# Hybrid layer: biased attention, RWKV recurrence, memory cross-attention, gated projections

A Trainium2 kernel in Tile, and a series of changes to it. Each change is traced through the code, then its result is given.

The kernel normalizes 256 tokens of width 2048, multiplies them by column slices of the weights, and feeds three branches whose gated projections are merged, projected and normalized at the end. Weights stream through three `raw` slots and are split into high and low parts for `pe`, while Python generators called lanes issue the attention and recurrence work between the jobs' products. A lane advances by clock ticks at its `yield` statements and by entries in `flags`, and a job's evacuation can run lanes with `force`. In the recurrence, `pairs_lane` prepares one group of two head pairs and `rw_lane` solves its two 128-token chunks. Tile orders reads and writes of tiles and hands out slots, four of them for the `psd` PSUM tag, while `tc.manual_schedule()` keeps the order in which the code issues work.

## The inputs

The reference program's inputs, by name, type and shape:

~~~text
x: float32 [1, 256, 2048]
mem: float32 [1, 256, 2048]
rel_bias: float32 [32, 12]
norm_g: float32 [1, 2048]
mem_norm_g: float32 [1, 2048]
w_in: float32 [1, 2048, 20672]
rw_mu_r: float32 [1, 1536]
rw_mu_k: float32 [1, 1536]
rw_mu_v: float32 [1, 1536]
rw_mu_w: float32 [1, 96]
rw_mu_a: float32 [1, 96]
rw_w0: float32 [1, 1536]
rw_w_decay2: float32 [1, 96, 1536]
rw_a0: float32 [1, 1536]
rw_w_aaa2: float32 [1, 96, 1536]
rw_k_k: float32 [1, 1536]
rw_k_a: float32 [1, 1536]
rw_r_k: float32 [1, 24, 64]
rw_lnx_w: float32 [1, 1536]
rw_lnx_b: float32 [1, 1536]
w_mem_kv: float32 [1, 2048, 2048]
w_proj_a: float32 [1, 1536, 2048]
w_proj_b: float32 [1, 1536, 2048]
w_proj_c: float32 [1, 1024, 2048]
w_out: float32 [1, 2048, 2048]
final_norm_g: float32 [2048]
~~~

## The kernel

This version passes the check below. Parts that the changes do not touch are left out, as marked.

~~~python
import math
from collections import deque
from contextlib import ExitStack
import numpy as np
import concourse.bass as bass
import concourse.tile as tile
from concourse import mybir
from concourse._compat import with_exitstack
FT = mybir.dt.float32
FR = mybir.dt.float32r
AF = mybir.ActivationFunctionType
OP = mybir.AluOpType
AX = mybir.AxisListType
T = 256
D = 2048
HA = 12
BW = 1536
NG = 6
KC = 4
CW = 256
NEG = -1.0e30
DECAY = -math.exp(-0.5)
def bucket_onehot():
    dist = 255 - np.arange(256)
    nf = np.maximum(dist, 16).astype(np.float32)
    large = 16 + (np.log(nf / np.float32(16)) / np.float32(math.log(8.0)) * np.float32(16)).astype(np.int32)
    b = np.where(dist < 16, dist, np.minimum(large, 31))
    return (np.arange(32)[:, None] == b[None, :]).astype(np.float32)
@with_exitstack
def tile_hybrid(ctx: ExitStack, tc: tile.TileContext, x, mem, rel_bias, norm_g, mem_norm_g, w_in,
# ... lines 31 to 34 left out
    const = ctx.enter_context(tc.tile_pool(name="const", bufs=1))
    big = ctx.enter_context(tc.tile_pool(name="big", bufs=1))
    wp = ctx.enter_context(tc.tile_pool(name="wp", bufs=1))
    stat = ctx.enter_context(tc.tile_pool(name="stat", bufs=2))
    psum = ctx.enter_context(tc.tile_pool(name="psum", bufs=1, space=bass.MemoryType.PSUM))
    dram = ctx.enter_context(tc.tile_pool(name="dram", bufs=1, space=bass.MemoryType.DRAM))
    ctx.enter_context(tc.manual_schedule())
    def ps_main():
        return psum.tile([128, 512], FT, name="pm", bufs=4)
    used = [0]
    def ps_side():
        used[0] += 1
        return psum.tile([128, 512], FT, name="psd", bufs=4)
    hT = big.tile([128, 16, 2, 256], FR, name="hT")
    ya = big.tile([128, 12, 256], FT, name="ya")
    yb = big.tile([128, 12, 256], FT, name="yb")
    p0 = ExitStack()
    xp = p0.enter_context(tc.tile_pool(name="xp", bufs=1))
    x_sb = xp.tile([128, 2, D], FT, name="x_sb")
    xv = x[0].rearrange("(t p) d -> p t d", p=128)
    for h in range(2):
        for t in range(2):
            cs = slice(h * D // 2, (h + 1) * D // 2)
            (nc.scalar if t else nc.sync).dma_start(x_sb[:, t, cs], xv[:, t, cs])
    ident = const.tile([128, 128], FT, name="ident")
    pool.memset(ident, 1.0)
    pool.affine_select(ident, ident, pattern=[[1, 128]], compare_op=OP.is_equal, fill=0.0,
                       base=0, channel_multiplier=-1)
    epsc = const.tile([128, 2], FT, name="epsc")
    pool.memset(epsc[:, 0:1], 1e-6)
    pool.memset(epsc[:, 1:2], 64e-5)
    warm = const.tile([128, 1], FT, name="warm")
    def load_sqrt():
        act.activation(warm, epsc[:, 0:1], AF.Sqrt)
    load_sqrt()
    def flat(ap):
        n = 1
        for s in ap.shape:
            n *= s
        return bass.AP(tensor=ap.tensor, offset=ap.offset, ap=[[128, n // 128], [1, 128]])
    PC = {}
    def load_params(which, tag, eng):
        prow = xp.tile([128, 128], FT, name="prow" + tag)
# ... lines 78 to 90 left out
    def turn_params(prow, tag, n=128):
        p = ps_side()
        pe.transpose(p[:, 0:n], prow[0:n], ident[0:n, 0:n])
        par[tag] = const.tile([128, n], FT, name="par" + tag)
        dve.tensor_copy(par[tag], p[:, 0:n])
    def pcol(nm, i, n=128):
        tag, c = PC[nm]
        return par[tag][0:n, c + i:c + i + 1]
# ... lines 99 to 102 left out
    def rsqrt_a(ss, n, scale, eps, tag):
        s = stat.tile([128, n], FT, name="rs_s" + tag)
        act.activation(s, ss, AF.Sqrt, scale=scale, bias=epsc[:, eps:eps + 1])
        v = stat.tile([128, n], FT, name="rs_v" + tag)
        dve.tensor_scalar(v, ss, scale, (1e-6, 64e-5)[eps], op0=OP.mult, op1=OP.add)
        return v, s
    def rsqrt_b(v, s, n, tag):
        r = stat.tile([128, n], FT, name="rs_r" + tag)
        dve.reciprocal(r, s)
        dve.tensor_tensor(s, r, r, OP.mult)
        dve.scalar_tensor_tensor(s, s, -0.5, v, op0=OP.mult, op1=OP.mult)
        dve.scalar_tensor_tensor(r, s, 1.5, r, op0=OP.add, op1=OP.mult)
        return r
# ... lines 116 to 121 left out
        def fin():
            for a in range(2):
                g = pcol(g_nm, k + a)
                act.activation(dst[:, k + a, 0], two(p)[:, a], AF.Copy, scale=g)
            for a in range(2):
                g = pcol(g_nm, k + a)
                dve.scalar_tensor_tensor(dst[:, k + a, 1], two(p)[:, a], g, dst[:, k + a, 0].bitcast(FT),
                                         op0=OP.mult, op1=OP.subtract)
        return fin
    def norm_T(src, g_nm, dst, scr):
        ss = stat.tile([128, 2], FT, name="nt_ss")
        sp = stat.tile([128, 2, 2], FT, name="nt_sp")
        H = D // 2
# ... lines 135 to 145 left out
        for h in range(2):
            cs = slice(h * H, (h + 1) * H)
            act.activation(src[:, 0, cs], src[:, 0, cs], AF.Copy, scale=rstd[:, 0:1])
            dve.tensor_scalar(src[:, 1, cs], src[:, 1, cs], rstd[:, 1:2], None, op0=OP.mult)
        yield 2
        for k in range(0, 16, 2):
            turned(src, g_nm, dst, k)()
            yield 1
    def split(dst, src):
        act.activation(dst[:, :, 0], src, AF.Copy)
        dve.tensor_tensor(dst[:, :, 1], src, dst[:, :, 0].bitcast(FT), OP.subtract)
# ... lines 157 to 159 left out
    def add_lane(gen, rest=0):
        lanes.append([clock[0] + rest, gen, 0])
    def later(rest, fn, *a):
        def g():
            fn(*a)
            yield 1
        add_lane(g(), rest)
    def step(ln):
        try:
            d = next(ln[1])
            d, more = d if isinstance(d, tuple) else (d or 1, 0)
            ln[0], ln[2] = clock[0] + d, more
        except StopIteration:
            lanes.remove(ln)
    def step_lanes():
        clock[0] += 1
        n = used[0]
        due = [ln for ln in lanes if ln[0] <= clock[0]]
        for ln in due:
            if not ln[2]:
                step(ln)
        for ln in due:
            if ln[2] and ln[0] <= clock[0]:
                if used[0] != n or clock[0] >= ln[0] + ln[2]:
                    ln[2] = 0
                    step(ln)
    def force(*keys):
        n = 0
        while not all(k in flags for k in keys):
            step_lanes()
            n += 1
            assert n < 3000, (keys, "stuck")
    def drain():
        n = 0
        while lanes:
            step_lanes()
            n += 1
            assert n < 3000, "stuck"
    def wait(*keys):
        while not all(k in flags for k in keys):
            yield 1
    class Job:
        def __init__(self, w, c0, n, kt, a, evac, mode="fm", m=128, before=None, pre=None, add=dve):
            self.w, self.c0, self.n, self.kt, self.a = w, c0, n, kt, a
            self.evac, self.mode, self.m, self.before, self.pre, self.add = evac, mode, m, before, pre, add
            self.kc = 2 if mode == "wide" else KC
    RAWA, SPA = 3, 3
# ... lines 207 to 209 left out
    def issue_dma(eng=nc.sync):
        i = at["dma"]
        j, c = seq[i]
        raw = wp.tile([128, KC * CW], FT, name="raw", bufs=RAWA)
        r = raw[:, 0:j.kc * j.n].rearrange("p (k n) -> p k n", k=j.kc)
        W = j.w.shape[-1]
        eng.dma_start(r, bass.AP(tensor=j.w.tensor, offset=j.w.offset + c * j.kc * 128 * W + j.c0,
                                     ap=[[W, 128], [128 * W, j.kc], [1, j.n]]))
        raws[i] = r
        at["dma"] += 1
    def issue_split(eng=dve, hold=None):
        i = at["split"]
        j, c = seq[i]
        wt = wp.tile([128, KC * 2 * CW], FR, name="wt", bufs=SPA + 1)
# ... lines 224 to 226 left out
        def low():
            eng.tensor_tensor(w[:, :, 1], r, w[:, :, 0].bitcast(FT), OP.subtract)
        if hold is None:
            low()
        else:
# ... lines 232 to 234 left out
    def prefetch(i, lim):
        while True:
            if at["dma"] < len(seq) and at["dma"] - at["split"] < RAWA:
                issue_dma()
            elif at["split"] < min(at["dma"], i + SPA + 1, lim):
                issue_split()
            else:
                break
    def products(j, ps, f, c, w):
        a = j.a() if callable(j.a) else j.a
        for k in range(j.kc):
# ... lines 246 to 253 left out
            if j.mode == "wide" or j is seq[-1][0]:
                for n, (l, r) in enumerate(((hi, w[:, k, 0]), (hi, w[:, k, 1]), (lo, w[:, k, 0]))):
                    pe.matmul(ps[:, 0:j.n], l, r, start=first and n == 0, stop=last and n == 2)
                continue
            pe.matmul(ps[0:j.m], hi, both, start=first, stop=last, skip_group_check=True)
            pe.matmul(ps[0:j.m, 256:512], lo, top, start=False, stop=last, skip_group_check=True)
    def take(j, ps, f):
        if f == 0:
            j.t = wp.tile([128, 2, 256], FT, name="et")
# ... lines 263 to 276 left out
    def issue_mm(i):
        j, c = seq[i]
        if c == 0:
            if j.before:
                j.before()
            j.ps = [None, None]
        if j.pre:
            j.pre(c)
# ... lines 285 to 307 left out
    def two(p):
        return p.rearrange("p (a t) -> p a t", a=2)
    w_in2, wm2 = w_in[0], w_mem_kv[0]
    QA, KA, VA, ZA = 0, 1536, 3072, 4608
    RB, KB, VB, ZB = 6144, 7680, 9216, 10752
    LW, QC, ZC, GT = 12288, 12480, 13504, 14528
    E = {}
    p1 = ExitStack()
    def open_p1():
        nm = [0]
        rw = p1.enter_context(tc.tile_pool(name="rw", bufs=1))
        E["rw"] = rw
        for k, sh in (("GS", [128, 8, 4, 128]), ("XF", [128, 8, 128]), ("X64", [64, 8, 64]),
                      ("S", [128, 2, 128])):
            E[k] = rw.tile(sh, FT, name=k)
        for k in ("XF", "X64", "S"):
            pool.memset(E[k], 0.0)
        for v in vds:
            for o in (0, 128):
                pool.dma_start(v[0:1, o:o + 128].rearrange("o (q n) -> o q n", q=2), E["S"][0:1, :, 64:128])
        for k in ("lw", "la"):
            E[k] = rw.tile([96, 256], FT, name=k + "_t")
    msk = const.tile([128, 2, 128], FT, name="msk")
    ones = const.tile([128, 1], FT, name="ones")
    vds = [dram.tile([257, 256], FT, name="vd%d" % i) for i in range(2)]
    fd = dram.tile([HA, 385], FT, name="fd")
    fr = dram.tile([HA, 128, 385], FT, name="fr")
    def consts_lane():
        rb = xp.tile([32, HA], FT, name="rb")
        oh = xp.tile([32, 256], FT, name="oh")
        pool.dma_start(rb, rel_bias)
        pool.dma_start(oh, onehot)
        pool.memset(msk, 1.0)
        pool.affine_select(msk[:, 0], msk[:, 0], pattern=[[1, 128]], compare_op=OP.is_gt, fill=0.0,
                           base=0, channel_multiplier=-1)
        pool.affine_select(msk[:, 1], msk[:, 1], pattern=[[1, 128]], compare_op=OP.is_ge, fill=0.0,
                           base=0, channel_multiplier=-1)
        pool.memset(ones, 1.0)
        fb = xp.tile([HA, 385], FT, name="fb")
        pool.memset(fb[:, 256:385], NEG)
        yield 1
        turn_params(prow2, "2")
        for nm in ("a0", "w0", "ka"):
            c = PC[nm][1]
            dve.tensor_scalar(par["2"][:, c:c + 12], par["2"][:, c:c + 12], 0.5, None, op0=OP.mult)
        p = ps_side()
        pe.matmul(p[0:HA, 0:256], rb, oh, start=True, stop=True)
        dve.tensor_copy(fb[:, 0:256], p[0:HA, 0:256])
        nc.scalar.dma_start(fd, fb)
        later(3, spread_rows, 0)
        yield 1
    def spread_rows(g):
        nc.scalar.dma_start(fr[2 * g:2 * g + 2], bass.AP(tensor=fd.tensor, offset=fd.offset + 2 * g * 385,
                                                         ap=[[385, 2], [0, 128], [1, 385]]))
    def shift_lerp(dst, d, mu, done, m=128):
        raw = E["rw"].tile([128, 2, 257], FT, name="lraw")
        pool.memset(raw[0:m, :, 0:1], 0.0)
        def fin():
            for i in range(2):
                dve.scalar_tensor_tensor(dst[i], d[0:m, i], mu[i], raw[0:m, i, 1:257], op0=OP.mult, op1=OP.add)
            done()
        def got():
            pool.tensor_tensor(d[0:m], raw[0:m, :, 0:256], raw[0:m, :, 1:257], OP.subtract)
            later(2, fin)
        return [raw[0:m, i, 1:257] for i in range(2)], got
    def lora_evac(d):
        p0.close()
        open_p1()
        def done():
            act.activation(E["lw"], E["lw"], AF.Tanh)
            flags["lora"] = True
        return shift_lerp([E["lw"], E["la"]], d, [pcol("muw", 0, 96), pcol("mua", 0, 96)], done, m=96)
    St = {}
    def rkv_evac(g, nm, mu):
        def f(d):
            if g:
                force(("rkv_free", g - 1))
            t = E["rw"].tile([128, 2, 256], FT, name=nm)
            St[nm, g] = t
            def done():
                flags[nm, g] = True
            return shift_lerp([t[:, 0], t[:, 1]], d, [pcol(mu, 2 * g), pcol(mu, 2 * g + 1)], done)
        return f
    def v_evac(g):
        def f(ps, t):
            if t == 0:
                if g:
                    force(("rw", g - 2))
                for i in range(2):
                    St["v", g + i] = E["rw"].tile([128, 2, 256], FT, name="vt", bufs=3)
            for i in range(2):
                act.activation(St["v", g + i][:, t], two(ps)[:, i], AF.Copy)
            if t == 1:
                add_lane(v_lane(g), 2)
        return f
    def v_lane(g0):
        for g in (g0, g0 + 1):
            vt = St["v", g]
            sh = E["rw"].tile([128, 2, 256], FT, name="vsh")
            mu = E["rw"].tile([128, 1, 256], FT, name="muv")
            vd = vds[g % 2]
            nc.sync.dma_start(vd[1:257].rearrange("(t p) v -> p t v", p=128), vt)
            pool.dma_start(mu[:, 0], bass.AP(tensor=mu_v.tensor, offset=mu_v.offset + g * 256, ap=[[0, 128], [1, 256]]))
            yield 3
            nc.sync.dma_start(sh, vd[0:256].rearrange("(t p) v -> p t v", p=128))
            yield 3
            pool.tensor_tensor(sh, sh, vt, OP.subtract)
            pool.tensor_tensor(sh, sh, mu.to_broadcast([128, 2, 256]), OP.mult)
            yield 2
            dve.tensor_tensor(vt, vt, sh, OP.add)
            flags["V", g] = True
            yield 1
    def silu_evac(g, nm, free):
        def f(t):
            if g:
                force((free, g - 1))
            z = E["rw"].tile([128, 2, 256], FT, name=nm)
            St[nm, g] = z
            def fin():
                dve.tensor_tensor(z, z, t, OP.mult)
                flags[nm, g] = True
            def got():
                later(2, act.activation, t, z, AF.Sigmoid)
                later(3, fin)
            return [z[:, 0], z[:, 1]], got
        return f
    def keep_evac(nm, g):
        def f(_):
            if g:
                force(("scores", g - 1))
            t = E["rw"].tile([128, 2, 256], FT, name=nm)
            St[nm, g] = t
            return [t[:, 0], t[:, 1]], lambda: later(1, lambda: flags.update({(nm, g): True}))
        return f
    def va_evac(g):
        def f(ps, t):
            if t == 0:
                if g:
                    force(("attn", g - 1))
                for i in range(2):
                    St["va", g + i] = E["rw"].tile([128, 2, 256], FT, name="va", bufs=2)
            for i in range(2):
                act.activation(St["va", g + i][:, t], two(ps)[:, i], AF.Copy)
                if t == 1:
                    flags["va", g + i] = True
        return f
    def pairs_lane(g):
        rw = E["rw"]
        c0 = g * 256
        yield from wait("lora")
        if g:
            yield from wait(("decay_free", g - 1))
        wd = rw.tile([96, 256], FT, name="wd")
        wa = rw.tile([96, 256], FT, name="wa")
        pool.dma_start(wd, w_decay2[0][:, c0:c0 + 256])
        pool.dma_start(wa, w_aaa2[0][:, c0:c0 + 256])
        yield (3, 2) if g else 3
        p = ps_side()
        sg = rw.tile([128, 2, 256], FT, name="sg")
# ... lines 467 to 471 left out
        av = rw.tile([128, 2, 256], FT, name="av")
# ... lines 473 to 477 left out
        ep = rw.tile([128, 2, 2, 129], FT, name="ep")
        en = rw.tile([128, 2, 2, 129], FT, name="en")
# ... lines 480 to 486 left out
        mid = rw.tile([128, 2, 2, 1], FT, name="mid")
        dve.tensor_copy(mid, ep[:, :, :, 64:65])
        dve.tensor_tensor(ep[:, :, :, 0:65], ep[:, :, :, 0:65], mid.to_broadcast([128, 2, 2, 65]), OP.subtract)
        act.activation(en, ep, AF.Exp, scale=-0.5 * DECAY)
        act.activation(ep, ep, AF.Exp, scale=0.5 * DECAY)
        yield 1
        yield from wait(("R", g), ("K", g))
        r, k = St.pop(("R", g)), St.pop(("K", g))
        kk = rw.tile([128, 2, 256], FT, name="kk")
        km = rw.tile([128, 2, 256], FT, name="km")
        for q in range(2):
            pr = 2 * g + q
            act.activation(kk[:, q], k[:, q], AF.Copy, scale=pcol("kk", pr))
            dve.tensor_scalar(km[:, q], av[:, q], -1.0, pcol("ka", pr), op0=OP.add, op1=OP.mult)
        dve.scalar_tensor_tensor(km, km, 1.0, k, op0=OP.add, op1=OP.mult)
        sq = rw.tile([128, 2, 256], FT, name="sg")
        act.activation(sq, kk, AF.Square)
        AR = rw.tile([128, 2, 2, 2, 128], FT, name="AR", bufs=2)
        nb = rw.tile([128, 2, 2, 2], FT, name="nb", bufs=2)
        bs = rw.tile([128, 2, 2, 2], FT, name="bs", bufs=2)
        esc = rw.tile([128, 2], FT, name="esc", bufs=2)
        def c2(t):
            return t.rearrange("p q (c j) -> p q c j", c=2)
        dve.tensor_tensor(AR[:, :, :, 1], c2(r), ep[:, :, :, 1:129], OP.mult)
        yield 1
        for q in range(2):
# ... lines 513 to 515 left out
        if g:
            yield from wait(("gram", g - 1))
        yield 1
        BK = rw.tile([128, 2, 2, 256], FT, name="BK")
        dve.tensor_tensor(BK[:, :, :, 0:128], c2(av), en[:, :, :, 1:129], OP.mult)
        dve.tensor_tensor(BK[:, :, :, 128:256], c2(km), en[:, :, :, 1:129], OP.mult)
        dve.tensor_tensor(esc, ep[:, :, 0, 128], en[:, :, 1, 0], OP.mult)
        flags["decay_free", g] = True
        yield 1
        if g:
            yield from wait(("half_free", g - 1))
        for t, o in ((sq, nb), (r, bs)):
            p = ps_side()
            pv = p.rearrange("p (c q t) -> p c q t", c=2, q=2)
            for c in range(2):
# ... lines 531 to 535 left out
        tok = rw.tile([128, 2, 2, 128], FT, name="tok")
        p = ps_side()
        pv = p.rearrange("p (a q c) -> p a q c", a=2, q=2)
        for a in range(2):
            for q in range(2):
                pe.transpose(pv[:, a, q], BK[:, q, 0, 128 * (1 - a):128 * (2 - a)], ident)
        act.activation(tok[:, :, 0], pv[:, 0], AF.Copy)
        for q in range(2):
            dve.tensor_tensor(tok[:, q, 1].rearrange("p (h v) -> p h v", h=2), pv[:, 1, q].rearrange("p (h v) -> p h v", h=2),
                              nb[:, 0, q].rearrange("p (h o) -> p h o", o=1).to_broadcast([128, 2, 64]), OP.mult)
        flags["rkv_free", g] = True
        add_lane(rw_lane(g, AR, BK, tok, nb, bs, esc))
        yield 1
    def rw_lane(g, AR, BK, tok, nb, bs, esc):
        rw, GS, XF, X64 = (E[k] for k in ("rw", "GS", "XF", "X64"))
        S = E["S"]
        vt = None
        halves = [slice(64 * h, 64 * h + 64) for h in range(2)]
        for c in range(2):
            if g:
                yield from wait((("half_free", "state_free")[c], g - 1))
            for q in range(2):
                pv = [ps_side().rearrange("p (w x t) -> p w x t", w=2, x=2) for h in range(2)]
                for w in range(2):
                    for h, rows in enumerate(halves):
                        pe.matmul(pv[h][:, w].rearrange("p x t -> p (x t)"), BK[rows, q, c, w * 128:(w + 1) * 128],
                                  AR[rows, q, c].rearrange("p x t -> p (x t)"), start=True, stop=True)
                for h in range(2):
                    u = c * 4 + q * 2 + h
                    dve.scalar_tensor_tensor(GS[:, u, 0:2], pv[h][:, 0], nb[:, c, q, h:h + 1], msk, op0=OP.mult, op1=OP.mult)
                    dve.tensor_tensor(GS[:, u, 2:4], pv[h][:, 1], msk, OP.mult)
            yield 1
        flags["gram", g] = True
        def from_v(c):
            W = rw.tile([128, 2, 4, 64], FT, name="W")
            p = ps_side()
            pv = p[:, 0:256].rearrange("p (i v) -> p i v", i=4)
            for q in range(2):
                if c:
                    pe.matmul(p[:, q * 128:q * 128 + 128], AR[:, q, 1, 0], S[:, q], start=True, stop=False,
                              skip_group_check=True)
                for h, rows in enumerate(halves):
                    pe.matmul(pv[:, 2 * q + h], GS[:, c * 4 + 2 * q + h, 2], vt[:, c, 128 * q + 64 * h:128 * q + 64 * h + 64], start=(c == 0), stop=True,
                              skip_group_check=True)
            act.activation(W[:, 0], pv, AF.Copy)
            return W
        d1 = dram.tile([4, 8, 32, 32], FT, name="d1", bufs=2)
        d2 = dram.tile([32, 8, 4, 32], FT, name="d2", bufs=2)
        D4 = [slice(32 * d, 32 * d + 32) for d in range(4)]
        for d, s in enumerate(D4):
            nc.sync.dma_start(d1[d].rearrange("u s t -> s u t"), GS[s, :, 0, s])
        if g:
            yield from wait(("turned", g - 1))
        NB = rw.tile([128, 32, 32], FT, name="NB")
        X = rw.tile([128, 8, 32], FT, name="X")
        tmp = rw.tile([128, 2, 64], FT, name="fs_t")
        pool.memset(X, 0.0)
        for r in range(4):
            pool.memset(X[D4[r]].rearrange("p k c -> p (k c)")[:, r:256:36], 1.0)
        yield 1
        for s in D4:
            nc.sync.dma_start(NB[s], d1.rearrange("d u s t -> (d u) s t"))
        yield 2
        for c in range(31, 0, -1):
            k0 = max(0, (c - 3 + 3) // 4)
            m = 8 - k0
            half = (c // 2, c) if c > 3 else (0, c)
            parts = [half] + ([(0, c // 2)] if c > 3 else [])
            tv = []
            for lo, hi in parts:
                t = tmp[:, len(tv):len(tv) + 1, 0:m * (hi - lo)].rearrange("p o (k n) -> p (o k) n", k=m)
                tv.append(t)
                dve.tensor_tensor(t, X[:, k0:8, c:c + 1].to_broadcast([128, m, hi - lo]),
                                  NB[:, lo:hi, c].rearrange("p (o n) -> p o n", o=1).to_broadcast([128, m, hi - lo]),
                                  OP.mult)
            for t, (lo, hi) in zip(tv, parts):
                dve.tensor_tensor(X[:, k0:8, lo:hi], X[:, k0:8, lo:hi], t, OP.add)
            if c % 3 == 0 and c < 31:
                yield 1
        for r, s in enumerate(D4):
            nc.sync.dma_start(d2[:, :, r], X[s])
        yield 1
        XN = rw.tile([128, 8, 32], FT, name="XN", tag="X")
        XT = rw.tile([128, 8, 32], FT, name="XT")
        for d, s in enumerate(D4):
            nc.sync.dma_start(XN[s], d2[8 * d:8 * d + 8].rearrange("u k r c -> (k r) u c"))
        yield 3
        dve.transpose(XT, XN)
        yield 1
        for s in D4:
            pool.tensor_copy(XF[s, :, s], XT[s])
        Z = rw.tile([128, 8, 32], FT, name="Z", tag="fs_t")
        p = ps_side()
        pv = p[:, 0:256].rearrange("p (u s) -> p u s", u=8)
        for b in (0, 64):
            lo, hi = slice(b, b + 32), slice(b + 32, b + 64)
            for u in range(8):
                pe.matmul(pv[hi, u], GS[lo, u, 0, hi], XN[lo, u], start=True, stop=True,
                          tile_position=(b, b + 32))
        for hi in (slice(32, 64), slice(96, 128)):
            act.activation(Z[hi], pv[hi], AF.Copy)
        for s in D4[0:2]:
            act.activation(X64[s, :, s], XN[s], AF.Copy)
        yield from wait(("V", g))
        vt = St["v", g]
        W = from_v(0)
        yield 1
# ... lines 643 to 654 left out
        Z2 = rw.tile([128, 8, 64], FT, name="Z2", tag="NB")
        p = ps_side()
        pv = p.rearrange("p (u s) -> p u s", u=8)
        for u in range(8):
            pe.matmul(pv[64:128, u], GS[0:64, u, 0, 64:128], X64[:, u], start=True, stop=True)
        act.activation(Z2[64:128], pv[64:128], AF.Copy)
        yield 1
# ... lines 662 to 667 left out
        YT = rw.tile([128, 2, 2, 128], FT, name="YT", tag="NB")
        for c in range(2):
            if c:
                W = from_v(1)
# ... lines 672 to 678 left out
            if c == 0:
                p = ps_side()
                pv = p[:, 0:128].rearrange("p (q v) -> p q v", q=2)
                for q in range(2):
                    for h, rows in enumerate(halves):
                        pe.matmul(pv[rows, q], tok[:, q, 0, rows], vt[:, 0, 128 * q + 64 * h:128 * q + 64 * h + 64], start=True, stop=False)
                        pe.matmul(pv[rows, q], tok[:, q, 1, rows], W[:, 1, q * 2 + h], start=False, stop=True)
                for rows in halves:
                    dve.tensor_tensor(S[rows, :, rows], pv[rows],
                                      esc[rows].rearrange("p (q o) -> p q o", o=1).to_broadcast([64, 2, 64]), OP.mult)
            p = ps_side()
            pv = p[:, 0:256].rearrange("p (q t) -> p q t", q=2)
            for q in range(2):
                if c:
                    pe.matmul(pv[:, q], S[:, q], AR[:, q, 1, 1], start=True, stop=False, skip_group_check=True)
                for h, rows in enumerate(halves):
                    u = c * 4 + 2 * q + h
                    pe.matmul(pv[rows, q], vt[:, c, 128 * q + 64 * h:128 * q + 64 * h + 64], GS[:, u, 3], start=(c == 0), stop=False,
                              skip_group_check=True)
                    pe.matmul(pv[rows, q], W[:, 1, 2 * q + h], GS[:, u, 1], start=False, stop=True,
                              skip_group_check=True)
            act.activation(YT[:, c], pv, AF.Copy)
            if c == 0:
                flags["half_free", g] = True
            yield 1
        flags["state_free", g] = True
        lnw = rw.tile([128, 1, 256], FT, name="lnw")
        pool.dma_start(lnw[:, 0], bass.AP(tensor=lnx_w.tensor, offset=lnx_w.offset + g * 256, ap=[[0, 128], [1, 256]]))
        yield 1
        Y = rw.tile([128, 8, 64], FT, name="Y")
# ... lines 709 to 714 left out
        mean = rw.tile([128, 8], FT, name="gn_m")
        dve.tensor_reduce(mean, py, AX.X, OP.add)
        dve.tensor_scalar(mean, mean, 1.0 / 64, None, op0=OP.mult)
        def b64(t):
            return t.rearrange("p (u o) -> p u o", o=1).to_broadcast([128, 8, 64])
        dve.tensor_tensor(Y, py, b64(mean), OP.subtract)
        yield 1
        Yq = rw.tile([128, 8, 64], FT, name="Yq")
        act.activation(Yq, Y, AF.Square)
        yield 1
        var = rw.tile([128, 8], FT, name="gn_v")
# ... lines 726 to 730 left out
        dve.tensor_tensor(Y, Y, b64(rstd), OP.mult)
        Yc = Y.rearrange("p (c x) v -> p c (x v)", c=2)
        pool.tensor_tensor(Yc, Yc, lnw.to_broadcast([128, 2, 256]), OP.mult)
        for c in range(2):
            dve.tensor_tensor(
                Yq[:, c * 4:c * 4 + 4].rearrange("p (q h) v -> p q h v", q=2),
                vt[:, c].rearrange("p (q h v) -> p q h v", q=2, h=2),
                bs[:, c].rearrange("p q (h o) -> p q h o", o=1).to_broadcast([128, 2, 2, 64]), OP.mult)
        yield 2
        dve.tensor_tensor(Y, Y, Yq, OP.add)
        yield 2
        yield from wait(("zsb", g))
        yield (1, 2)
        p = ps_side()
        pv = p.rearrange("p (q c t) -> p q c t", q=2, c=2)
        for q in range(2):
            for c in range(2):
                pe.transpose(pv[:, q, c], Y[:, c * 4 + 2 * q:c * 4 + 2 * q + 2].rearrange("p h v -> p (h v)"), ident)
        z = St.pop(("zsb", g))
# ... lines 750 to 754 left out
    def attn_a(g):
# ... lines 756 to 758 left out
        bias = rw.tile([128, 2, 256], FT, name="bias")
        pool.dma_start(bias, bass.AP(tensor=fr.tensor, offset=fr.offset + 2 * g * 128 * 385 + 127,
                                     ap=[[384, 128], [128 * 385, 2], [1, 256]]))
        yield from wait(("qa", g), ("ka", g))
        if g:
            yield from wait(("soft", g - 1))
        q, k = St[("qa", g)], St[("ka", g)]
        p1_, p0_ = ps_side(), ps_side()
# ... lines 767 to 771 left out
        s = rw.tile([128, 2, 384], FT, name="as")
# ... lines 773 to 775 left out
        mx = rw.tile([128, 2, 2], FT, name="amx", bufs=2)
        sm = rw.tile([128, 2, 2], FT, name="asm", bufs=2)
# ... lines 778 to 784 left out
        yield 1
        dve.reciprocal(sm, sm)
        yield 1
        for h in range(2):
            for i, sl in parts:
                act.activation(s[:, h, sl], s[:, h, sl], AF.Copy, scale=sm[:, i, h:h + 1])
        yield (2, 2)
        pT = rw.tile([128, 2, 384], FT, name="pT")
        for h in range(2):
            p = ps_side()
            for i, o in ((0, 256), (1, 0), (2, 128)):
                pe.transpose(p[:, i * 128:i * 128 + 128], s[:, h, o:o + 128], ident)
            act.activation(pT[:, h], p[:, 0:384], AF.Copy)
        flags["soft", g] = True
        yield from wait(("va", g))
        yield (1, 2)
        v = St[("va", g)]
        p = ps_side()
        for h in range(2):
            pe.matmul(p[:, h * 256:h * 256 + 256], v[:, 0, h * 128:h * 128 + 128], pT[:, h, 0:256],
                      start=True, stop=False, skip_group_check=True)
            pe.matmul(p[:, h * 256 + 128:h * 256 + 256], v[:, 1, h * 128:h * 128 + 128], pT[:, h, 256:384],
                      start=False, stop=True, skip_group_check=True)
        yield from wait(("zsa", g))
        dve.tensor_tensor(ya[:, 2 * g:2 * g + 2], two(p), St[("zsa", g)], OP.mult)
        flags["attn", g] = True
# ... lines 811 to 815 left out
    def x_stats():
        scr = xp.tile([128, 2, D // 2], FT, name="nt_scr")
        sp = stat.tile([128, 2, 2], FT, name="x_sp")
# ... lines 819 to 830 left out
        ss = stat.tile([128, 2], FT, name="x_ss")
# ... lines 832 to 836 left out
    def x_quarter(q):
        r, cs = norm_r[0], slice(512 * q, 512 * q + 512)
        act.activation(x_sb[:, 0, cs], x_sb[:, 0, cs], AF.Copy, scale=r[:, 0:1])
        dve.tensor_scalar(x_sb[:, 1, cs], x_sb[:, 1, cs], r[:, 1:2], None, op0=OP.mult)
        fins[q] = [turned(x_sb, "g", hT, 4 * q + 2 * a) for a in range(2)]
    def lora_pre(c):
# ... lines 843 to 859 left out
    RJ, AJ = [], []
# ... lines 861 to 868 left out
    VJ = [Job(w_in2, VA + 512 * i, 512, 16, hT, va_evac(2 * i), mode="wide") for i in range(3)]
    AJ = AJ[0:3] + VJ[0:1] + AJ[3:8] + VJ[1:2] + AJ[8:14] + AJ[15:17] + VJ[2:3] + [AJ[14], AJ[17]]
    BJ = [Job(w_in2, VB + 512 * i, 512, 16, hT, v_evac(2 * i), mode="wide") for i in range(3)]
# ... lines 872 to 875 left out
    def open_p2():
        drain()
        p1.close()
        late = ctx.enter_context(tc.tile_pool(name="late", bufs=1))
        E["ycs"] = late.tile([128, 8, 2, 256], FR, name="ycs")
        cw = p2.enter_context(tc.tile_pool(name="cw", bufs=1))
        E["cw"] = cw
        E["mT"] = cw.tile([128, 16, 2, 256], FR, name="mT")
        E["zc"] = cw.tile([128, 8, 256], FT, name="zc")
        pm = ExitStack()
        mw = pm.enter_context(tc.tile_pool(name="mw", bufs=1))
        m_sb = mw.tile([128, 2, D], FT, name="m_sb")
        scr = mw.tile([128, 2, D // 2], FT, name="m_scr")
        nc.sync.dma_start(m_sb, mem[0].rearrange("(t p) d -> p t d", p=128))
        def mem_lane():
            yield 5
            yield from norm_T(m_sb, "mg", E["mT"], scr)
            flags["mT"] = True
            pm.close()
            E["aw"] = p2.enter_context(tc.tile_pool(name="aw", bufs=1))
        add_lane(mem_lane())
    def c_evac(nm, i, where):
        def f(t):
            def high():
                St[nm, i] = x = E[where].tile([128, 2, 2, 256], FR, name=nm, bufs=2)
                act.activation(x[:, :, 0], t, AF.Copy)
            def low():
                x = St[nm, i]
                dve.tensor_tensor(x[:, :, 1], t, x[:, :, 0].bitcast(FT), OP.subtract)
                flags[nm, i] = True
            def got():
                later(2, high)
                later(3, low)
            return [t[:, 0], t[:, 1]], got
        return f
    def vmm_evac(i):
        def f(ps, t):
            if t == 0:
                for h in range(2):
                    St["vmm", i + h] = E["aw"].tile([128, 2, 2, 256], FR, name="vmm", bufs=2)
            for h in range(2):
                act.activation(St["vmm", i + h][:, t, 0], two(ps)[:, h], AF.Copy)
            def low():
                for h in range(2):
                    x = St["vmm", i + h][:, t]
                    dve.tensor_tensor(x[:, 1], two(ps)[:, h], x[:, 0].bitcast(FT), OP.subtract)
                    if t == 1:
                        flags["vmm", i + h] = True
            low()
        return f
    def zc_evac(i):
        def f(t):
            z = E["zc"][:, 2 * i:2 * i + 2]
            def fin():
                dve.tensor_tensor(z, z, t, OP.mult)
                flags["zc", i] = True
            def got():
                later(2, act.activation, t, z, AF.Sigmoid)
                later(3, fin)
            return [z[:, 0], z[:, 1]], got
        return f
    def three(o, l, r, first, last):
        for n, (x, y) in enumerate(((0, 0), (0, 1), (1, 0))):
            pe.matmul(o, l(x), r(y), start=first and n == 0, stop=last and n == 2)
    def attn_c(h):
        zc = E["zc"]
        yield from wait(("qc", h), ("kmm", h))
        q, km = St["qc", h], St["kmm", h]
        cw = E["aw"]
# ... lines 945 to 949 left out
        mx = cw.tile([128, 4], FT, name="cmx", bufs=2)
        s = cw.tile([128, 2, 256], FT, name="cs", bufs=2)
        dve.tensor_reduce(mx[:, 0:2], pv, AX.X, OP.max)
        dve.tensor_scalar(mx[:, 0:2], mx[:, 0:2], -1.0 / 16, None, op0=OP.mult)
        yield 1
        for t in range(2):
# ... lines 956 to 959 left out
        for t in range(2):
            dve.tensor_scalar(s[:, t], s[:, t], mx[:, 2 + t:3 + t], None, op0=OP.mult)
        yield 1
        p = ps_side()
# ... lines 964 to 967 left out
        pT = cw.tile([128, 2, 2, 256], FR, name="cpT", bufs=2)
        act.activation(pT[:, :, 0], two(p), AF.Copy)
        dve.tensor_tensor(pT[:, :, 1], two(p), pT[:, :, 0].bitcast(FT), OP.subtract)
        yield 1
        yield from wait(("vmm", h))
        vm = St["vmm", h]
        p = ps_side()
# ... lines 975 to 978 left out
        yt = cw.tile([128, 2, 256], FT, name="yt", bufs=2)
        act.activation(yt, pv, AF.Copy)
        yield from wait(("zc", h))
        yield 1
        dve.tensor_tensor(yt, yt, zc[:, 2 * h:2 * h + 2], OP.mult)
# ... lines 984 to 986 left out
    def start_c():
        force("mT")
        for h in range(4):
            add_lane(attn_c(h))
# ... lines 991 to 997 left out
    def open_p3():
        drain()
        p2.close()
        late2 = ctx.enter_context(tc.tile_pool(name="late2", bufs=1))
        E["late2"] = late2
        E["mg"] = late2.tile([128, 16, 2, 256], FR, name="mg")
        p3 = s3.enter_context(tc.tile_pool(name="p3", bufs=1))
        for nm, n in (("a", 12), ("b", 12)):
            E["y" + nm + "s"] = p3.tile([128, n, 2, 256], FR, name="y" + nm + "s")
        def split_lane():
            for nm, y in (("a", ya), ("b", yb)):
                for i in range(0, 12, 2):
                    split(E["y" + nm + "s"][:, i:i + 2], y[:, i:i + 2])
                    yield 1
                flags["y" + nm + "s"] = True
        add_lane(split_lane())
    gates = {"n": 0}
    def quad(y, i):
        return y[:, 4 * i:4 * i + 4].rearrange("p (f a) n -> p f (a n)", f=2)
    def gate_evac(ps, f):
        if f == 0:
            force("yas")
            gates["g"] = quad(ya, 1 + gates["n"] % 2)
            gates["n"] += 1
        act.activation(gates["g"][:, f], ps, AF.Sigmoid)
# ... lines 1023 to 1035 left out
    def proj_evac(nm, c):
        def evac(ps, f):
# ... lines 1038 to 1046 left out
            dve.tensor_tensor(acc[:, f], acc[:, f], g, OP.add)
            if nm == "c" and f == 1:
                add_lane(turn_merged(c, acc))
        return evac
    wps = {"a": (w_proj_a[0], 12), "b": (w_proj_b[0], 12), "c": (w_proj_c[0], 8)}
    for c in range(4):
        for i, nm in enumerate("abc"):
            jobs.append(Job(w_in2, GT + i * D + c * 512, 512, 16, hT, gate_evac, mode="wide",
                            before=(open_p3 if c == 0 and i == 0 else None)))
            w, kt = wps[nm]
            jobs.append(Job(w, c * 512, 512, kt, lambda nm=nm: E["y" + nm + "s"], proj_evac(nm, c), mode="wide",
                            before=((lambda nm=nm: force("y" + nm + "s")) if c == 0 and nm != "c" else None)))
    def open_p4():
        s3.close()
        p4 = ctx.enter_context(tc.tile_pool(name="p4", bufs=1))
        E["p4"] = p4
        load_sqrt()
        E["xo"] = p4.tile([128, 2, D], FT, name="xo")
        E["xg"] = p4.tile([128, 2, D], FT, name="xg")
        E["sso"] = p4.tile([128, 2, 8], FT, name="sso")
        pool.memset(E["sso"], 0.0)
        E["gfin"] = p4.tile([128, 1, D], FT, name="gfin")
        nc.sync.dma_start(E["xo"], xv)
        nc.scalar.dma_start(E["gfin"], bass.AP(tensor=final_norm_g.tensor, offset=final_norm_g.offset,
                                               ap=[[0, 128], [1, D]]))
    def by_g(c0, n):
        cs = slice(c0, c0 + n)
        pool.tensor_tensor(E["xg"][:, :, cs], E["xo"][:, :, cs],
                           E["gfin"][:, :, cs].to_broadcast([128, 2, n]), OP.mult)
    def out_wide(c):
        cs = slice(c * 512, c * 512 + 512)
        def evac(ps, f):
            xo = E["xo"][:, f, cs]
            dve.tensor_tensor(xo, ps, xo, OP.add)
            def square():
                o = E["p4"].tile([128, 512], FT, name="osw", bufs=2)
                act.activation(o, xo, AF.Square, accum_out=E["sso"][:, f, c:c + 1])
            later(1 + f, square)
            if f == 1:
                by_g(c * 512, 512)
        return evac
    def out_evac(c):
        def f(t):
            cs = slice(c * 256, c * 256 + 256)
            xo = E["xo"]
            def squares():
                for f in range(2):
                    act.activation(t[:, f], xo[:, f, cs], AF.Square, accum_out=E["sso"][:, f, c:c + 1])
            def got():
                by_g(c * 256, 256)
                later(2, squares)
            return [xo[:, f, cs] for f in range(2)], got
        return f
    def out_sums(c):
        if c == 3:
            E["ob"] = E["p4"].tile([128, 2], FT, name="ob")
            dve.tensor_reduce(E["ob"], E["sso"][:, :, 0:7], AX.X, OP.add)
            dve.tensor_scalar(E["ob"], E["ob"], 1.0 / D, 1e-6, op0=OP.mult, op1=OP.add)
    def out_half(t, ps):
        xo, xg, ob = E["xo"], E["xg"], E["ob"][:, t:t + 1]
        acc, v, s, y, u = (E["p4"].tile([128, 1], FT, name="o_" + nm, bufs=2) for nm in "avsyu")
        cs = slice(1792, 2048)
        o = E["p4"].tile([128, 256], FT, name="osq", bufs=2)
# ... lines 1110 to 1118 left out
        for i in range(4):
            cs = slice(512 * i, 512 * i + 512)
            dve.tensor_scalar(xo[:, t, cs], xg[:, t, cs], u, y, op0=OP.mult, op1=OP.mult)
            (nc.scalar if i % 2 else nc.sync).dma_start(ov[:, t, cs], xo[:, t, cs])
    wo = w_out[0]
    jobs += [Job(wo, c * 512, 512, 16, lambda: E["mg"], out_wide(c), mode="wide", before=(open_p4 if c == 0 else None),
# ... lines 1125 to 1135 left out
_INS = ['x', 'mem', 'rel_bias', 'norm_g', 'mem_norm_g', 'w_in', 'rw_mu_r', 'rw_mu_k', 'rw_mu_v', 'rw_mu_w',
        'rw_mu_a', 'rw_w0', 'rw_w_decay2', 'rw_a0', 'rw_w_aaa2', 'rw_k_k', 'rw_k_a', 'rw_r_k', 'rw_lnx_w',
        'rw_lnx_b', 'w_mem_kv', 'w_proj_a', 'w_proj_b', 'w_proj_c', 'w_out', 'final_norm_g']
_OUTS = [((1, 256, 2048), 'float32')]
def kernel(**inputs):
# ... lines 1141 to 1147 left out
    for name in _INS + ['onehot']:
        a = bucket_onehot() if name == 'onehot' else _np.ascontiguousarray(inputs[name])
        arrays[f"in_{name}_dram"] = a
        args.append(nc.dram_tensor(f"in_{name}_dram", a.shape, _mybir.dt.from_np(a.dtype), kind="ExternalInput").ap())
    for i, (shape, dtype) in enumerate(_OUTS):
        dt = _mybir.dt.from_np(_np.dtype(dtype))
        args.append(nc.dram_tensor(f"out_{i}_dram", shape, dt, kind="ExternalOutput").ap())
# ... lines 1155 to 1160 left out
~~~

## The check

Each version is built for the chip and then run in the instruction-level simulator with its race detector on. The run must end, and the outputs must be finite and agree with the reference within bounds. A version can fail by a data race (a PSUM bank conflict among them), a semaphore race, a deadlock, NaN or inf, wrong values, a read of memory that it has not written, or a refusal by the build. The simulator fills memory that was never written with NaN and refuses most reads of bytes that still belong to an earlier tile. Tile gives a tile its slot at its first write; tiles of one tag take their slots in the order in which the code first writes them, while other ready work may be reordered; a deadlock over slots is found when the kernel is built.

## Change 1, to the kernel above

~~~diff
--- before.py
+++ after.py
@@ -322,14 +322,10 @@
             E[k] = rw.tile(sh, FT, name=k)
         for k in ("XF", "X64", "S"):
             pool.memset(E[k], 0.0)
-        for v in vds:
-            for o in (0, 128):
-                pool.dma_start(v[0:1, o:o + 128].rearrange("o (q n) -> o q n", q=2), E["S"][0:1, :, 64:128])
         for k in ("lw", "la"):
             E[k] = rw.tile([96, 256], FT, name=k + "_t")
     msk = const.tile([128, 2, 128], FT, name="msk")
     ones = const.tile([128, 1], FT, name="ones")
-    vds = [dram.tile([257, 256], FT, name="vd%d" % i) for i in range(2)]
     fd = dram.tile([HA, 385], FT, name="fd")
     fr = dram.tile([HA, 128, 385], FT, name="fr")
     def consts_lane():
@@ -405,11 +401,10 @@
             vt = St["v", g]
             sh = E["rw"].tile([128, 2, 256], FT, name="vsh")
             mu = E["rw"].tile([128, 1, 256], FT, name="muv")
-            vd = vds[g % 2]
-            nc.sync.dma_start(vd[1:257].rearrange("(t p) v -> p t v", p=128), vt)
+            pool.memset(sh[0:1, 0], 0.0)
             pool.dma_start(mu[:, 0], bass.AP(tensor=mu_v.tensor, offset=mu_v.offset + g * 256, ap=[[0, 128], [1, 256]]))
-            yield 3
-            nc.sync.dma_start(sh, vd[0:256].rearrange("(t p) v -> p t v", p=128))
+            nc.sync.dma_start(sh[1:128], vt[0:127])
+            nc.sync.dma_start(sh[0:1, 1], vt[127:128, 0])
             yield 3
             pool.tensor_tensor(sh, sh, vt, OP.subtract)
             pool.tensor_tensor(sh, sh, mu.to_broadcast([128, 2, 256]), OP.mult)
~~~

The change drops the DRAM buffers `vds` and builds the one-token shift `sh` in `v_lane` from a memset of one row and two DMAs straight out of `vt`. Two things are to be checked: whether the three writes to `sh` cover every row once with the row of the preceding token, and whether both DMAs have read `vt` before the in-place add overwrites it.

`vt` is `[128, 2, 256]` and keeps token 128·t + p at partition p, block t. `nc.sync.dma_start(sh[1:128], vt[0:127])` fills 127 partitions in both blocks, 254 rows, each from one partition lower, which is the preceding token. `nc.sync.dma_start(sh[0:1, 1], vt[127:128, 0])` gives token 128 the row of token 127. `pool.memset(sh[0:1, 0], 0.0)` gives token 0 the zero row that the DRAM buffer had received from the zeroed `S`. 254 + 1 + 1 is 256 rows, none written twice.

`dve.tensor_tensor(vt, vt, sh, OP.add)` reads the `sh` that two `pool.tensor_tensor` operations have rewritten. The first of them reads all of `sh`, so Tile makes it wait for both DMAs. The Trainium skill, "DMA: Bandwidth & Descriptors", states that a full count of 16 means all data has landed, and bytes landed in `sh` have been read from `vt`. The add therefore follows both reads.

The lane loses one `yield 3` but takes no `ps_side` tile, and `("V", g)` is still raised only after the add.

Verdict: it passes the check.

Result: the version passed the check.

## Change 2, on top of change 1

~~~diff
--- before.py
+++ after.py
@@ -544,7 +544,6 @@
     def rw_lane(g, AR, BK, tok, nb, bs, esc):
         rw, GS, XF, X64 = (E[k] for k in ("rw", "GS", "XF", "X64"))
         S = E["S"]
-        vt = None
         halves = [slice(64 * h, 64 * h + 64) for h in range(2)]
         for c in range(2):
             if g:
@@ -570,7 +569,7 @@
                     pe.matmul(p[:, q * 128:q * 128 + 128], AR[:, q, 1, 0], S[:, q], start=True, stop=False,
                               skip_group_check=True)
                 for h, rows in enumerate(halves):
-                    pe.matmul(pv[:, 2 * q + h], GS[:, c * 4 + 2 * q + h, 2], vt[:, c, 128 * q + 64 * h:128 * q + 64 * h + 64], start=(c == 0), stop=True,
+                    pe.matmul(pv[:, 2 * q + h], GS[:, c * 4 + 2 * q + h, 2], tok[:, q, c, rows], start=(c == 0), stop=True,
                               skip_group_check=True)
             act.activation(W[:, 0], pv, AF.Copy)
             return W
~~~

The change removes the line `vt = None` and makes the second operand of the `GS` matmuls in `from_v` a slice of `tok` instead of a slice of `vt`. Two things are to be checked: whether `vt` is bound in `rw_lane` before each of its remaining uses, and whether `tok[:, q, c, rows]` holds the same values as the `vt` slice it replaces for both values of `c`.

With `vt = None` gone, the one binding in `rw_lane` is `vt = St["v", g]`, right after `yield from wait(("V", g))` and above `W = from_v(0)`. The remaining reads, in the `S` matmuls, the `YT` matmuls and the `Yq` product, all stand below it. The name is bound at each of them.

`tok` is filled in `pairs_lane` from transposes of `BK[:, q, 0, 128 * (1 - a):128 * (2 - a)]`, where the fixed 0 selects chunk 0. For a = 0 the columns are 128:256, which hold `c2(km)` times `en`. For a = 1 they are 0:128, `c2(av)` times `en`, and the copy scales them by `nb`. The third index of `tok` thus selects one of two operands of chunk 0, not a token chunk.

The replaced slice held 64 value channels of one head for the 128 tokens of chunk `c`. Both slices are `[128, 64]`, so the matmul builds. `W[:, 0]` now receives `GS` times scaled keys for c = 0 and `GS` times the scaled `av` half for c = 1. No value vector enters either `GS` product, and the recurrence's output is wrong.

Verdict: it gives wrong values.

Result: the version gave wrong values.

~~~text
output 0 (1, 256, 2048): relative error 9.523e-01 (under 2e-2 is asked for); farthest at (0, 183, 2035): 28.47933006286621 for -20.185699462890625
~~~

## Change 3, to the kernel above

This one passes the check and is taken as given; a later change starts from it.

~~~diff
--- before.py
+++ after.py
@@ -521,7 +521,7 @@
         dve.tensor_tensor(BK[:, :, :, 128:256], c2(km), en[:, :, :, 1:129], OP.mult)
         dve.tensor_tensor(esc, ep[:, :, 0, 128], en[:, :, 1, 0], OP.mult)
         flags["decay_free", g] = True
-        yield 1
+        yield 2
         if g:
             yield from wait(("half_free", g - 1))
         for t, o in ((sq, nb), (r, bs)):
@@ -583,7 +583,7 @@
         d2 = dram.tile([32, 8, 4, 32], FT, name="d2", bufs=2)
         D4 = [slice(32 * d, 32 * d + 32) for d in range(4)]
         for d, s in enumerate(D4):
-            nc.sync.dma_start(d1[d].rearrange("u s t -> s u t"), GS[s, :, 0, s])
+            pool.dma_start(d1[d].rearrange("u s t -> s u t"), GS[s, :, 0, s])
         if g:
             yield from wait(("turned", g - 1))
         NB = rw.tile([128, 32, 32], FT, name="NB")
@@ -594,7 +594,7 @@
             pool.memset(X[D4[r]].rearrange("p k c -> p (k c)")[:, r:256:36], 1.0)
         yield 1
         for s in D4:
-            nc.sync.dma_start(NB[s], d1.rearrange("d u s t -> (d u) s t"))
+            pool.dma_start(NB[s], d1.rearrange("d u s t -> (d u) s t"))
         yield 2
         for c in range(31, 0, -1):
             k0 = max(0, (c - 3 + 3) // 4)
@@ -613,12 +613,12 @@
             if c % 3 == 0 and c < 31:
                 yield 1
         for r, s in enumerate(D4):
-            nc.sync.dma_start(d2[:, :, r], X[s])
+            pool.dma_start(d2[:, :, r], X[s])
         yield 1
         XN = rw.tile([128, 8, 32], FT, name="XN", tag="X")
         XT = rw.tile([128, 8, 32], FT, name="XT")
         for d, s in enumerate(D4):
-            nc.sync.dma_start(XN[s], d2[8 * d:8 * d + 8].rearrange("u k r c -> (k r) u c"))
+            pool.dma_start(XN[s], d2[8 * d:8 * d + 8].rearrange("u k r c -> (k r) u c"))
         yield 3
         dve.transpose(XT, XN)
         yield 1
~~~

## Change 4, on top of change 3

~~~diff
--- before.py
+++ after.py
@@ -456,7 +456,7 @@
         c0 = g * 256
         yield from wait("lora")
         if g:
-            yield from wait(("decay_free", g - 1))
+            yield from wait(("decay_free", g - 1), ("rkv_free", g - 1))
         wd = rw.tile([96, 256], FT, name="wd")
         wa = rw.tile([96, 256], FT, name="wa")
         pool.dma_start(wd, w_decay2[0][:, c0:c0 + 256])
@@ -491,6 +491,8 @@
         act.activation(ep, ep, AF.Exp, scale=0.5 * DECAY)
         yield 1
         yield from wait(("R", g), ("K", g))
+        if g > 1:
+            yield from wait(("state_free", g - 2))
         r, k = St.pop(("R", g)), St.pop(("K", g))
         kk = rw.tile([128, 2, 256], FT, name="kk")
         km = rw.tile([128, 2, 256], FT, name="km")
@@ -503,7 +505,7 @@
         act.activation(sq, kk, AF.Square)
         AR = rw.tile([128, 2, 2, 2, 128], FT, name="AR", bufs=2)
         nb = rw.tile([128, 2, 2, 2], FT, name="nb", bufs=2)
-        bs = rw.tile([128, 2, 2, 2], FT, name="bs", bufs=2)
+        bs = rw.tile([128, 2, 2, 2], FT, name="bs", bufs=3)
         esc = rw.tile([128, 2], FT, name="esc", bufs=2)
         def c2(t):
             return t.rearrange("p q (c j) -> p q c j", c=2)
@@ -693,7 +695,7 @@
                     pe.matmul(pv[:, q], S[:, q], AR[:, q, 1, 1], start=True, stop=False, skip_group_check=True)
                 for h, rows in enumerate(halves):
                     u = c * 4 + 2 * q + h
-                    pe.matmul(pv[rows, q], vt[:, c, 128 * q + 64 * h:128 * q + 64 * h + 64], GS[:, u, 3], start=(c == 0), stop=False,
+                    pe.matmul(pv[rows, q], tok[:, q, c, rows], GS[:, u, 3], start=(c == 0), stop=False,
                               skip_group_check=True)
                     pe.matmul(pv[rows, q], W[:, 1, 2 * q + h], GS[:, u, 1], start=False, stop=True,
                               skip_group_check=True)
@@ -734,13 +736,12 @@
         for c in range(2):
             dve.tensor_tensor(
                 Yq[:, c * 4:c * 4 + 4].rearrange("p (q h) v -> p q h v", q=2),
-                vt[:, c].rearrange("p (q h v) -> p q h v", q=2, h=2),
+                tok[:, :, c].rearrange("p q (h v) -> p q h v", h=2),
                 bs[:, c].rearrange("p q (h o) -> p q h o", o=1).to_broadcast([128, 2, 2, 64]), OP.mult)
         yield 2
         dve.tensor_tensor(Y, Y, Yq, OP.add)
         yield 2
         yield from wait(("zsb", g))
-        yield (1, 2)
         p = ps_side()
         pv = p.rearrange("p (q c t) -> p q c t", q=2, c=2)
         for q in range(2):
~~~

The change adds `rkv_free` and `state_free` waits to `pairs_lane`, gives `bs` three slots, replaces `vt` by `tok` in the `YT` matmuls and the `Yq` product, and drops the yield before the final transposes. Two things are to be checked: whether the added waits can always be met by lanes and jobs already under way, and whether `tok` holds the values that `vt` supplied at both places.

`rkv_free` of group g - 1 is raised by that group's own `pairs_lane`, and `state_free` of g - 2 by an `rw_lane` whose waits name only g - 2 and g - 3. Neither needs the waiting lane. `tok` holds transposed halves of `BK` for chunk 0, scaled `km` and scaled `av`, and no values, so both replacements compute wrong numbers. The build meets another fault before any number exists.

`tok` has one slot. In the version it starts from, its last read is the `S` matmul under `if c == 0:`, before `flags["half_free", g] = True`. Now the `Yq` product reads it, five printed yields after that flag. The last wait of `pairs_lane` of group 1 is for `half_free` of group 0; after it come `act.activation(tok[:, :, 0], pv[:, 0], AF.Copy)`, the tile's first write, and `dve.tensor_tensor(tok[:, q, 1]`, with no printed yield between.

So the `dve` write precedes group 0's `Yq` product on `dve`, a strict FIFO by the Trainium skill, "PSUM — Partial Sum Buffer". Both writes wait for the slot, and the slot waits for the read behind the `dve` write. `low()` cannot free `raw`, the unread `ps_side` tiles use up four `psd` slots, and everything stops.

Verdict: it deadlocks.

Result: the version deadlocked.

~~~text
DeadlockException: Deadlock detected!
Tile tok_1858 (needed by I-1864, InstActivation from kernel.py::544) is waiting for a slot of tag 'tok' (without tag= or offset=, a tile's tag is its name) of pool 'rw' (bufs=1); all of that tag's slots are held by tok_764.
Tile raw_1871 (needed by I-1872, InstDMACopy from kernel.py::216) is waiting for a slot of tag 'raw' (without tag= or offset=, a tile's tag is its name) of pool 'wp' (bufs=3); all of that tag's slots are held by raw_1741, raw_1795, raw_1824.
Tile psd_1907 (needed by I-1909, InstMatmult from kernel.py::563) is waiting for a slot of tag 'psd' (without tag= or offset=, a tile's tag is its name) of pool 'psum' (bufs=4); all of that tag's slots are held by psd_1859, psd_1885, psd_1897, psd_1898.
[cut]
~~~

## Change 5, on top of change 1

~~~diff
--- before.py
+++ after.py
@@ -688,7 +688,7 @@
                     pe.matmul(pv[:, q], S[:, q], AR[:, q, 1, 1], start=True, stop=False, skip_group_check=True)
                 for h, rows in enumerate(halves):
                     u = c * 4 + 2 * q + h
-                    pe.matmul(pv[rows, q], vt[:, c, 128 * q + 64 * h:128 * q + 64 * h + 64], GS[:, u, 3], start=(c == 0), stop=False,
+                    pe.matmul(pv[rows, q], tok[:, q, c, rows], GS[:, u, 3], start=(c == 0), stop=False,
                               skip_group_check=True)
                     pe.matmul(pv[rows, q], W[:, 1, 2 * q + h], GS[:, u, 1], start=False, stop=True,
                               skip_group_check=True)
@@ -729,13 +729,12 @@
         for c in range(2):
             dve.tensor_tensor(
                 Yq[:, c * 4:c * 4 + 4].rearrange("p (q h) v -> p q h v", q=2),
-                vt[:, c].rearrange("p (q h v) -> p q h v", q=2, h=2),
+                tok[:, :, c].rearrange("p q (h v) -> p q h v", h=2),
                 bs[:, c].rearrange("p q (h o) -> p q h o", o=1).to_broadcast([128, 2, 2, 64]), OP.mult)
         yield 2
         dve.tensor_tensor(Y, Y, Yq, OP.add)
         yield 2
         yield from wait(("zsb", g))
-        yield (1, 2)
         p = ps_side()
         pv = p.rearrange("p (q c t) -> p q c t", q=2, c=2)
         for q in range(2):
~~~

The change replaces `vt` by slices of `tok` in the matmuls with `GS[:, u, 3]` and in the `Yq` product, and removes the `yield (1, 2)` before the final transposes of `Y`. Two things are to be checked: whether `tok[:, q, c]` carries the shifted values of chunk `c` that `vt` carries, and whether `ps_side` slots are free in order when the transposes follow the `zsb` wait directly.

`tok` is built from `BK[:, q, 0, 128 * (1 - a):128 * (2 - a)]`, so index 0 holds scaled `km` and index 1 scaled `av`, both of chunk 0. Neither is a shifted value, and the results would be wrong. The final transposes come after the `Yq` product in `rw_lane`, and the build stops before it can schedule them.

`tok` has `bufs=1`. Group 0's slot is now read by the c = 1 `YT` matmuls and by the `Yq` product, both after `flags["half_free", g] = True`, the product five printed yields after it. That flag is the last thing `pairs_lane` of group 1 waits for before `act.activation(tok[:, :, 0], pv[:, 0], AF.Copy)` and `dve.tensor_tensor(tok[:, q, 1]`. Those two stall on the slot. `dve` runs in order, and group 0's `Yq` product stands behind its own stalled write, so the slot never returns.

The tile under `tok`'s transposes stays unread in one `psd` slot. `rw_lane` of group 1 asks for two per `q`, 1 + 2 + 2 = 5 against four, and their read-outs are on `dve` too. `low()` is also there, so `raw` stays full.

Verdict: it deadlocks.

Result: the version deadlocked.

~~~text
DeadlockException: Deadlock detected!
Tile raw_1849 (needed by I-1850, InstDMACopy from kernel.py::216) is waiting for a slot of tag 'raw' (without tag= or offset=, a tile's tag is its name) of pool 'wp' (bufs=3); all of that tag's slots are held by raw_1712, raw_1758, raw_1800.
Tile tok_1836 (needed by I-1842, InstActivation from kernel.py::537) is waiting for a slot of tag 'tok' (without tag= or offset=, a tile's tag is its name) of pool 'rw' (bufs=1); all of that tag's slots are held by tok_741.
Tile psd_1886 (needed by I-1888, InstMatmult from kernel.py::556) is waiting for a slot of tag 'psd' (without tag= or offset=, a tile's tag is its name) of pool 'psum' (bufs=4); all of that tag's slots are held by psd_1837, psd_1863, psd_1876, psd_1877.
[cut]
~~~
